# A change to a kernel

A Trainium2 kernel in raw Bass. Each change is traced through the code before it is run; then its result is given, and at the end why.

## The inputs

From the reference program:

~~~python
D_MODEL = 1024
BATCH = 1
SEQ = 512
DEPTH = 2
N_EVEN = (DEPTH + 1) // 2
N_ODD = DEPTH // 2
D_FF = 2816
POOL_WINDOWS = (2, 4, 8, 16)
POOL_GROUPS = len(POOL_WINDOWS)
POOL_DIM = D_MODEL // 2
POOL_GROUP_DIM = POOL_DIM // POOL_GROUPS
MLA_HEADS = 8
QK_NOPE_DIM = D_MODEL // 16
QK_ROPE_DIM = D_MODEL // 32
QK_HEAD_DIM = QK_NOPE_DIM + QK_ROPE_DIM
V_HEAD_DIM = D_MODEL // 16
Q_LORA_RANK = 3 * D_MODEL // 8
KV_LORA_RANK = D_MODEL // 4
ROPE_THETA = 10000.0
Q_BLOCK = 128
MIX_IN_EVEN = POOL_DIM + Q_LORA_RANK + KV_LORA_RANK + QK_ROPE_DIM
MIX_OUT_EVEN = POOL_DIM + MLA_HEADS * V_HEAD_DIM
CONV_DIM = D_MODEL
CONV_WIDTH = 3
NORM_EPS = 1e-6
DEPTH_2 = 1
MIX_WIDTH = D_MODEL
FNET_WIDTH = MIX_WIDTH // 2
FNET_GROUPS = 4
FNET_GROUP_DIM = FNET_WIDTH // FNET_GROUPS
HEAD_DIM = 64
N_Q_HEADS = (MIX_WIDTH - FNET_WIDTH) // HEAD_DIM
N_KV_HEADS = 2
GQA_GROUP = N_Q_HEADS // N_KV_HEADS
ATTN_WIDTH = N_Q_HEADS * HEAD_DIM
KV_WIDTH = N_KV_HEADS * HEAD_DIM
GRID_W = 64
def setup_inputs(seed=0):
    out = dict(first_inputs(seed))
    for name, value in second_inputs(seed + 1).items():
        if name != "x":
            out[name + "_2"] = value
    return out
def setup_inputs(seed=0):
    import zlib
    import numpy as np
    out = dict(_drawn_inputs(seed))
    spreads = {}
    factors = {'a_q_a_norm': 8.0,
     'a_kv_a_norm': 5.697,
     'a_q_head_norm': 8.0,
     'a_k_head_norm': 8.0,
     'ffn1_norm_2': 4.35,
     'mix_norm_2': 3.957,
     'fnet_b_2': 29.45,
     'q_norm_2': 8.0,
     'k_norm_2': 8.0,
     'ffn2_norm_2': 4.732}
    for name, (base, spread) in spreads.items():
        noise = np.random.default_rng([zlib.crc32(name.encode()), seed]).standard_normal(out[name].shape)
        drawn = base * np.exp(spread * noise) if base else spread * noise
        out[name] = __import__('jax').numpy.asarray(drawn.astype(out[name].dtype))
    for name, factor in factors.items():
        out[name] = (out[name] * factor).astype(out[name].dtype)
    return out
~~~

## The kernel

This version passes the check below. Parts that the changes do not touch are left out, as marked.

~~~python
from collections import namedtuple
from contextlib import ExitStack
import numpy as np
import concourse.bass as bass
from concourse import mybir
from concourse.alu_op_type import AluOpType as ALU
F = mybir.dt.float32
R = mybir.dt.float32r
ACT = mybir.ActivationFunctionType
AX = mybir.AxisListType.X
T = 512
D = 1024
KT = D // 128
# ... lines 14 to 20 left out
BLOCKED = 12
PLAIN_KS = (*range(BLOCKED), 20, 21)
# ... lines 23 to 39 left out
HERE = "here"
# ... lines 41 to 50 left out
class Waits:
    def __init__(self, e, counting):
        self.e, self.counting, self.seen = e, counting, {}
    def wait_ge(self, event, name):
        if name is HERE:
            value = event.n
        elif isinstance(name, int):
            value = name
        elif self.counting:
            value = event.value.get(name, 1)
        else:
            value = event.value[name]
        if value > self.seen.get(event, 0):
            self.seen[event] = value
            self.e.wait_ge(event.sem, value)
class Counting:
    def wait_ge(self, *a, **k):
        return self
# ... lines 69 to 74 left out
def rows_of(w, k0, k1, n0, n1):
    return w[k0:k1, n0:n1].rearrange("(k p) n -> p k n", p=min(128, k1 - k0))
def chunks(w, k0, k1, n0, n1, per=None):
# ... lines 78 to 80 left out
    for k in range(k0, k1, per * 128):
# ... lines 82 to 92 left out
def chunks_rest(wg, wu, parts):
    f = wg.shape[1]
    n = f - GROUPED
    return [([(0, (0, n), 0, rows_of(wg, k0, k1, GROUPED, f)), (0, (n, 2 * n), 0, rows_of(wu, k0, k1, GROUPED, f))],
             2 * n, (k1 - k0) // 128) for k0, k1 in parts]
def chunks_ffn(s, wg, wu, wd):
    got = chunks_rest(wg, wu, FIRST if s == 1 else REST)
    for n0 in range(0, GROUPED, 512):
        blocks = {}
        for kh in range(2):
            for name, w, k0 in (("B11", wg, 0), ("B12", wu, 0), ("B21", wg, 512), ("B22", wu, 512)):
                k = k0 + 256 * kh
                blocks[name, kh] = ([(0, (0, 512), 0, rows_of(w, k, k + 256, n0, n0 + 512))], 512, 2)
        got.append((s, n0 == 0, blocks))
    for t0, t1, per in DOWN:
        if t0 == 4:
            blocks = {}
            for kh in range(2):
                for name, k0, n0 in (("B11", 0, 0), ("B12", 0, 512), ("B21", 512, 0), ("B22", 512, 512)):
                    k = 128 * BLOCKED + k0 + 256 * kh
                    blocks[name, kh] = ([(0, (0, 512), 0, rows_of(wd, k, k + 256, n0, n0 + 512))], 512, 2)
            got.append((s, None, blocks))
        got += chunks(wd, 0, 128 * BLOCKED, 128 * t0, 128 * t1, per) + chunks(wd, GROUPED, wd.shape[0], 128 * t0, 128 * t1)
# ... lines 116 to 122 left out
def plan(stream):
# ... lines 124 to 138 left out
    for c in stream:
# ... lines 140 to 154 left out
        for name in UNITS:
            for kh in range(2):
                b11, b12, b21, b22 = (("raw", raw[b, kh]) for b in ("B11", "B12", "B21", "B22"))
                part = ("part", kh + (2 if first is None else 0))
                source, total = {
                    "t1": (b12, (b11, b12, None) if first is None or first and s in ADDED_FIRST else (b12, b11, ALU.add)), "t2": (part, (b22, b12, ALU.add)),
                    "t3": (b11, (part, b11, ALU.subtract)), "t4": (part, (b21, part, ALU.add if first and kh else None)),
# ... lines 162 to 170 left out
def weight_stream(a):
# ... lines 172 to 174 left out
    for n0, n1 in ((0, 256), (256, 512), (896, 1024), (1024, 1184), (512, 768), (768, 896)):
        got += chunks(wi, 0, D, n0, n1, 8 if n1 - n0 == 128 else 4)
# ... lines 177 to 183 left out
    for k0 in (0, 512):
        for n0 in range(256 if k0 == 0 else 0, D, 256):
            got += chunks(a["a_w_out"][0], k0, k0 + 512, n0, n0 + 256)
    for s, w, l in ((3, "ffn2", 0), (4, "ffn1", 1)):
        got += chunks_ffn(s, a[w + "_w_gate"][l], a[w + "_w_up"][l], a[w + "_w_down"][l])
    for m in range(KT):
        for part in (1, 2, 0):
            n0 = part * D + m * 128
            got += chunks(a["c_w_in"][0], 0, D, n0, n0 + 128, 8)
    got += chunks_down(a["c_w_out"][0], D)
    got += chunks_ffn(6, a["ffn2_w_gate"][1], a["ffn2_w_up"][1], a["ffn2_w_down"][1])
    got += chunks_ffn(7, a["ffn1_w_gate_2"], a["ffn1_w_up_2"], a["ffn1_w_down_2"])
    for n0, n1 in ((1024, 1280), (512, 1024), (0, 256), (256, 512)):
        got += chunks(a["w_in_2"], 0, D, n0, n1)
# ... lines 198 to 200 left out
    for k0 in (0, 512):
        for n0 in range(0, D, 256):
            got += chunks(a["w_out_2"], k0, k0 + 512, n0, n0 + 256)
    got += chunks_ffn(9, a["ffn2_w_gate_2"], a["ffn2_w_up_2"], a["ffn2_w_down_2"])
    return got
def build(nc, a, out):
    ctx = ExitStack()
    with ctx:
# ... lines 209 to 211 left out
        def sb(name, shape, dt):
# ... lines 213 to 215 left out
            return nc.alloc_sbuf_tensor_at(name, shape, dt, offset=at)
        mm, whi, act, wlo, dve, pool = (Event(sem(n)) for n in ("mm", "whi", "act", "wlo", "dve", "pool"))
# ... lines 218 to 221 left out
        turned_in = [Event(sem(f"turned_in{m}")) for m in range(6)]
        X = sb("X", [128, KT, T], F)
        Xh_at = -(-(place[0] - 128) // 256) * 256 + 128
        Xh = sb("Xh", [128, KT, T], R)
        Xl_at = -(-(place[0] - 128) // 256) * 256 + 128
        Xl = sb("Xl", [128, KT, T], R)
        raw = [sb(f"raw{i}", [128, CAP], F) for i in PLAIN]
        wh = [sb(f"wh{i}", [128, CAP], R) for i in PLAIN]
        wl = [sb(f"wl{i}", [128, CAP], R) for i in PLAIN]
# ... lines 231 to 234 left out
        identR = sb("identR", [128, 128], R)
        onesR = sb("onesR", [128, 128], R)
        maskR = sb("maskR", [128, 128], R)
# ... lines 238 to 241 left out
        sq_at = -(-(place[0] - 128) // 256) * 256 + 128
# ... lines 243 to 246 left out
        diag = sb("diag", [128, 2, T], R)
        r4h = sb("r4h", [128, 4], R)
        r4l = sb("r4l", [128, 4], R)
# ... lines 250 to 258 left out
            return par[:, c:c + n]
        ident = col("ident", 0, 128)
        loads, units, release, sums_before, sum_behind, adds, group_loads = plan(weight_stream(a))
        stage_at = -(-(stage_base - 128) // 256) * 256 + 128
        def at(name, shape, dt, offset):
            return nc.alloc_sbuf_tensor_at(name, shape, dt, offset=stage_at + offset)
        H = at("H", [128, 22, 4, 128], F, 0)
        Hrest = at("Hrest", [128, 4, 256], F, 20 * 2048)
        Qf = [at(f"Qf{j}", [128, 4, 256], F, 16384 + 4096 * j) for j in range(3)]
        Hl = at("Hl", [128, 22, T], R, 0)
        Sf = [at(f"Sf{j}", [128, 4, 256], F, 4096 * j) for j in range(4)]
        Sh = [at(f"Sh{j}", [128, 4, 256], R, 45056 + 8192 * j) for j in range(4)]
        Sl = [at(f"Sl{j}", [128, 4, 256], R, 49152 + 8192 * j) for j in range(4)]
        part = [at(f"part{j}", [128, CAP], F, 77824 + 4096 * j) for j in range(2)]
        part += [at("part2", [128, CAP], F, 90112), nc.alloc_sbuf_tensor_at("part3", [128, CAP], F, offset=acc_at)]
        totals = part
        Dh = [nc.alloc_sbuf_tensor_at(f"Dh{j}", [128, 4, 256], R, offset=Xh_at + 4096 * j) for j in range(4)]
        Df = [nc.alloc_sbuf_tensor_at(f"Df{j}", [128, 4, 256], F, offset=Xl_at + 4096 * j) for j in range(4)]
        Dl = [nc.alloc_sbuf_tensor_at(f"Dl{j}", [128, 4, 256], R, offset=Xl_at + 4096 * j) for j in range(4)]
        wh.append(at("wh3", [128, CAP], R, 86016))
        wl.append(at("wl3", [128, CAP], R, 90112))
        raw += [at(f"raw{i}", [128, CAP], F, 94208 + 4096 * (i - 3)) for i in range(3, N_RAW)]
        Hh0, Hh16, Hh20 = at("Hh0", [128, 16, T], R, 45056), at("Hh16", [128, 4, T], R, 77824), at("Hh20", [128, 2, T], R, 86016)
        fin = at("fin", [128, KT, T], F, 94208)
        fsq = at("fsq", [128, T], F, 94208 + 16384)
        fdiag = [b[:, 0:T // 2] for b in sq]
        U1 = nc.alloc_sbuf_tensor_at("U1", [128, 2, T], F, offset=sq_at)
        U2 = nc.alloc_sbuf_tensor_at("U2", [128, 2, T], F, offset=rb_at)
        U3 = nc.alloc_sbuf_tensor_at("U3", [128, 2, T], F, offset=diag_at)
        squares3 = at("squares3", [128, 4, 4, 128], F, 45056 + 16384)
        squares5 = at("squares5", [128, 4, 4, 128], F, 77824)
        squares4 = nc.alloc_sbuf_tensor_at("squares4", [128, 2, 4, 128], F, offset=acc_at)
        def squares(m):
            return {3: squares3, 4: squares4, 5: squares5}[m][:, :, :, :] if m > 2 else H[:, 4 * m + 8:4 * m + 12, :, :]
        def block_moves(s, m):
            spans = [slice(32 * i, 32 * i + 32) for i in range(4)]
            for j in spans:
                for i in spans:
                    if m != 4:
                        k = 4 * min(m, 4)
                        yield H[j, k:k + 4, :, i], squares(m)[i, :, :, j]
                    else:
                        whole = (FFN[s][0] - GROUPED - j.start + 127) // 128
                        yield H[j, 20:20 + whole, :, i], squares4[i, 0:whole, :, j]
        def move_of(k):
            return 4 if k >= 20 else 5 if k >= 16 else k // 4
        def Hh(k):
            return Hh0[:, k, :] if k < 16 else Hh16[:, k - 16, :] if k < 20 else Hh20[:, k - 20, :]
        def source_of(n):
            where, i = units[n].source
            return (raw[loads[i].slot] if where == "raw" else part[i])[:, 0:units[n].nk * units[n].width]
        def part_of(n, bufs):
            return bufs[units[n].slot][:, 0:units[n].nk * units[n].width]
# ... lines 312 to 314 left out
        aRB = sb("a_RB", [128, 10, T], R)
        aQT = [sb(f"a_QT{i}", [128, 2, T], R) for i in range(2)]
        aKT = [sb(f"a_KT{i}", [128, 2, T], R) for i in range(2)]
        aV = sb("a_V", [128, 4, 8, 2, 64], R)
# ... lines 319 to 339 left out
        Y = [sb(n, [128, KT, T], R) for n in ("c_Yh", "c_Yl")]
# ... lines 341 to 343 left out
        gRB = sb("g_RB", [128, 8, T], R)
        gKT = sb("g_KT", [128, 2, 2, T], R)
        gV = sb("g_V", [128, 4, 2, 2, 64], R)
        gABh, gABl = (sb(n, [128, 4, 4, 128], R) for n in ("g_ABh", "g_ABl"))
        gQS = sb("g_QS", [128, 8, T], R)
        gfold = [sb(f"g_fold{i}", [128, T + 2], F) for i in range(2)]
        gZ = [sb(n, [128, 4, 128], R) for n in ("g_Zh", "g_Zl")]
# ... lines 351 to 390 left out
        def turned(m, k):
# ... lines 392 to 431 left out
        def tensor_program(e, w):
# ... lines 433 to 504 left out
            def last_tile(s, half):
# ... lines 506 to 531 left out
                for part, (q0, q1) in enumerate(HALVES):
                    name = ("down", s, 7, part)
                    bank = take(LAST[part][0], name)
                    for i, k in enumerate(PLAIN_KS):
# ... lines 536 to 539 left out
                        if k == 21 and half:
                            mm2(bank[:, q0:q1], h[:, kk, :], l[:, kk, :], Hh(k)[:, q0:q1], True, name)
                        else:
                            mm3(bank[:, q0:q1], h[:, kk, :], l[:, kk, :], Hh(k)[:, q0:q1], Hl[:, k, q0:q1], k == 0, k == 21,
# ... lines 544 to 573 left out
                        ready(k + kk)
                        sl = slice(128 * t, 128 * t + 128)
                        names = [("rest", s, t)] if last else []
                        if (kk, t) == order[-1]:
                            names.append(("used", u))
                        mm3(into[t][:, 0:2 * n], Xh[:, k + kk, sl], Xl[:, k + kk, sl], h[:, kk, :], l[:, kk, :],
                            k + kk == 0, last, *names)
                    k += nk
                    if hooks:
                        hooks.pop(0)()
            def product(s, g, into, name, lh, ll, kh0, column, start, amid=nothing):
                for kh in range(2):
                    u, h, l, _ = chunk()
                    for kk in range(2):
                        k, end = kh0 + 2 * kh + kk, kh == 1 and kk == 1
                        for i in range(2):
                            sl = slice(column + 128 * i, column + 128 * i + 128)
                            names = [("used", u)] if kk and i else []
                            if end and i:
                                names.append((name, s, g))
                            mm3(into[:, i, :], lh[:, k, sl], ll[:, k, sl], h[:, kk, :], l[:, kk, :],
                                start and kh == 0 and kk == 0, end, *names, again=not start)
                    if kh == 0:
                        amid()
            def blocked(s):
                a, b, d, x = pairs_of(s)
                def inputs(k0, q0):
                    def parts(k):
                        w.wait_ge(act, ("hh", s, k0 + k))
                        w.wait_ge(dve, ("hl", s, k0 + k))
                        return Hh(k0 + k)[:, q0:q0 + 256], Hl[:, k0 + k, q0:q0 + 256]
                    return parts
                def sums(j):
                    def parts(k):
                        w.wait_ge(act, ("Dh", s, j))
                        w.wait_ge(dve, ("Dl", s, j))
                        return Dh[j][:, k, :], Dl[j][:, k, :]
                    return parts
                def turned_product(p, name, parts, start=True):
                    into = take_pair(p, (name, s))
                    for kh in range(2):
                        u, h, l, _ = chunk()
                        for kk in range(2):
                            rh, rl = parts(2 * kh + kk)
                            for f in range(4):
                                fresh = start and f % 2 == 0 and kh == 0 and kk == 0
                                names = [("used", u)] if kk and f == 3 else []
                                if kh and kk and f == 3:
                                    names.append((name, s))
                                sl, q = slice(128 * f, 128 * f + 128), slice(256 * (f % 2), 256 * (f % 2) + 256)
                                o, again = into[:, f // 2, q], not fresh
                                e.matmul(o, l[:, kk, sl], rh, start=fresh, stop=True, skip_group_check=again)
                                e.matmul(o, h[:, kk, sl], rl, start=False, stop=True, skip_group_check=True)
                                i = e.matmul(o, h[:, kk, sl], rh, start=False, stop=True, skip_group_check=True)
                                if names:
                                    i.then_inc(mm.up(*names), 1)
                turned_product(a, "dA", inputs(BLOCKED, 0))
                turned_product(x, "dE", sums(2))
                turned_product(b, "dB", sums(1))
                turned_product(d, "dD", sums(0))
                turned_product(b, "dB2", inputs(BLOCKED + 4, 256))
                turned_product(a, "dA2", inputs(BLOCKED + 4, 0), False)
                turned_product(x, "dE2", sums(3), False)
                mm.also(("dused", s))
            def ffn(s):
                rest(s)
                def made(j):
                    w.wait_ge(act, ("Sh", s, j))
                    w.wait_ge(dve, ("Sl", s, j))
                a, b, d, x = pairs_of(s)
                for g in range(5):
                    product(s, g, take_pair(a, ("A", s, g)), "A", Xh, Xl, 0, 0, True,
                            stats(s, stat_bank(s))[0] if g == 0 and s == 1 else nothing)
                    made(2)
                    product(s, g, take_pair(x, ("E", s, g)), "E", Sh[2], Sl[2], 0, 0, True)
                    made(1)
                    product(s, g, take_pair(b, ("B", s, g)), "B", Sh[1], Sl[1], 0, 0, True)
                    made(0)
                    product(s, g, take_pair(d, ("D", s, g)), "D", Sh[0], Sl[0], 0, 0, True)
                    product(s, g, take_pair(b, ("B2", s, g)), "B2", Xh, Xl, 4, 256, True)
                    product(s, g, take_pair(a, ("A2", s, g)), "A2", Xh, Xl, 4, 0, False)
                    made(3)
                    product(s, g, take_pair(x, ("E2", s, g)), "E2", Sh[3], Sl[3], 0, 0, False)
                mm.also(("xused", s))
                half = last_block(s) < 128
                for t0, t1, _ in DOWN if s < 9 else DOWN[0:-1]:
                    if t0 == 4:
                        blocked(s)
                    into = [take(down_bank(s, t), ("down", s, t)) for t in range(t0, t1)]
# ... lines 663 to 725 left out
            def attention(m, prepare, fill):
# ... lines 727 to 744 left out
                def output(h, part):
# ... lines 746 to 751 left out
                    w.wait_ge(act, ("turned", s, 4 * h + 1 + 2 * part))
                    w.wait_ge(dve, ("turned", s, 4 * h + 1 + 2 * part))
                    for j in js:
                        q0 = max(lo, 128 * j) if m.causal else lo
# ... lines 756 to 758 left out
                        e.matmul(bank[:, q0:hi], v, m.PTl[:, j, q0:hi], start=j == 0, stop=False)
                        i = e.matmul(bank[:, q0:hi], v, m.PTh[:, j, q0:hi], start=False, stop=j == js[-1])
# ... lines 761 to 816 left out
            def mixer_mla(s):
# ... lines 818 to 826 left out
                mm.also(("xused", s))
# ... lines 828 to 840 left out
                def latents(k0, kt, t):
                    sl = slice(t * 128, t * 128 + 128)
                    for k in range(k0, k0 + kt):
                        w.wait_ge(act, ("lat", s, k))
                        w.wait_ge(dve, ("lat", s, k))
                    return [(aRB[:, k, sl], aRB[:, 5 + k, sl]) for k in range(k0, k0 + kt)]
# ... lines 847 to 894 left out
            def mixer_conv(s):
# ... lines 896 to 900 left out
                mm.also(("xused", s))
# ... lines 902 to 905 left out
            def mixer_fnet(s):
                hooks = [nothing, *stats(s, 3, 4)]
                ready = x_ready(s)
                for blk, width in enumerate((256, 512)):
                    into = [4 * (1 - blk) + t for t in range(4)]
                    k0 = 0
                    while k0 < KT:
                        n, h, l, nk = chunk()
                        for t in range(4):
                            sl = slice(t * 128, t * 128 + 128)
                            if k0 == 0:
                                into[t] = take(into[t], ("tok", s, blk, t))
                            for k in range(nk):
                                kk = k0 + k
# ... lines 920 to 924 left out
                        k0 += nk
# ... lines 926 to 929 left out
                mm.also(("xused", s))
# ... lines 931 to 998 left out
        def scalar_program(e, w):
# ... lines 1000 to 1016 left out
            def use(chunks=1):
                for _ in range(chunks):
                    used[0] += 1
                    while split[0] < len(units) and split[0] - units[split[0]].ahead < used[0]:
                        high()
# ... lines 1022 to 1039 left out
            def copy(dst, src, *names, scale=1.0):
                e.activation(dst, src, ACT.Copy, scale=scale).then_inc(act.up(*names), 1)
# ... lines 1042 to 1053 left out
            def residual(s, kt, gain):
                for t0, t1, per in DOWN if s < 9 else DOWN[0:-1]:
                    if t0 > 0 or s == 5:
                        use(-(-kt // per))
                    for t in range(t0, t1):
                        if gain:
                            x_high(s, t, gain, "xused", s)
# ... lines 1061 to 1067 left out
            def hidden_high(s, k):
                rows = last_block(s) if k == 21 else 128
                w.wait_ge(mm, (("D", "B", "E", "E2", "E2", "E2")[k // 4], s, 4))
                w.wait_ge(turned_in[move_of(k)], ("turned", s, move_of(k)))
                if k == 8:
                    w.wait_ge(turned_in[3], ("turned", s, 3))
                copy(Hh(k)[0:rows, :], H[0:rows, k, :, :].rearrange("p t q -> p (t q)"), ("hh", s, k))
# ... lines 1075 to 1086 left out
            def ffn(s):
# ... lines 1088 to 1110 left out
                for g in range(5):
                    for u in range(14):
# ... lines 1113 to 1117 left out
                                w.wait_ge(mm, ("rest", s, t))
                                w.wait_ge(pool, ("r4", s))
                                e.activation(U2[:, t // 2, 256 * (t % 2):256 * (t % 2) + n], banks[rest_bank(s, t)][:, 0:n],
                                             ACT.Silu, scale=r4[s % 2][:, t:t + 1]).then_inc(act.up(("rest", s, t)), 1)
                        if u == 2 and g == 0:
                            w.wait_ge(dve, ("S3", s))
                            copy(Sh[0][:, :, :], Sf[0][:, :, :], ("Sh", s, 0))
                        if u == 3:
                            w.wait_ge(mm, ("A", s, g))
                            w.wait_ge(dve, ("gated", s, g))
                            copy(U2[:, :, :], pairs[pairs_of(s)[0]][:, :, :], ("U1", s, g), ("read", ("A", s, g)))
                        if u == 5 and g == 0:
                            w.wait_ge(dve, ("S4", s))
                            copy(Sh[3][:, :, :], Sf[3][:, :, :], ("Sh", s, 3))
                        if u == 10:
                            silu_late(s, g)
                        if u in (10, 11, 12) and g == 4:
                            for k in PLAIN_KS[2 * u - 20:2 * u - 18]:
                                hidden_high(s, k)
                if s == 1:
                    constants()
                for p in range(14):
                    if p in (0, 4, 8, 12):
# ... lines 1141 to 1159 stand in the diff
                        w.wait_ge(mm, ("dA", s))
                        copy(U2[:, :, :], pairs[pairs_of(s)[0]][:, :, :], ("dU1", s), ("read", ("dA", s)))
                for t in range(4):
                    use()
                    output(s, t, gain)
                for t0, t1, _ in DOWN[2:] if s < 9 else DOWN[2:-1]:
                    if t0 > 4:
                        use(3)
                    for t in range(t0, t1):
                        output(s, t, gain)
            def attention(m, prepare, fill):
                s = m.s
                def exponentials(k):
                    n, P = m.cols(k), m.P[k % len(m.P)]
                    w.wait_ge(dve, ("nb", s, k))
                    if k >= len(m.P):
                        w.wait_ge(mm, ("turn", s, k - len(m.P)))
                    elif not m.causal:
                        w.wait_ge(mm, ("kt", s, 1))
                        w.wait_ge(pool, ("tok", s, 1, 3))
                    e.activation(P[:, 0:n], banks[bank_of["score", s, k]][:, 0:n], ACT.Exp, **exp_args(m, k),
                                 accum_out=m.L[:, k:k + 1]).then_inc(act.up(("exp", s, k), ("read", ("score", s, k))), 1)
                def normalise(k):
# ... lines 1183 to 1188 left out
                def turned_high(k):
                    w.wait_ge(mm, ("turn", s, k))
                    w.wait_ge(mm, ("out", s, k // 4 - 1, k % 4 // 2) if k >= 4 else ("ahead", s))
                    copy(turned(m, k)[0], banks[bank_of["turn", s, k]][:, 0:m.cols(k)].rearrange("p (c q) -> p c q", q=128),
                         ("turned", s, k))
                def put(h):
                    rows, g = m.q_rows(h), 4 + h // 2
                    w.wait_ge(mm, ("out", s, h, 1))
                    w.wait_ge(mm, ("xused", s))
# ... lines 1198 to 1233 left out
            def mixer_mla(s):
# ... lines 1235 to 1267 left out
                w.wait_ge(act, HERE)
                e.activation(akrs[:, :, :], akrm[:, :, :], ACT.Square).then_inc(act.up(("krs", s)), 1)
                use()
                w.wait_ge(mm, ("xused", s))
# ... lines 1272 to 1333 left out
            def mixer_fnet(s):
# ... lines 1335 to 1384 left out
                w.wait_ge(mm, ("xused", s))
# ... lines 1386 to 1423 left out
            for part, (q0, q1) in enumerate(HALVES):
                w.wait_ge(dve, ("x", 9, 7, part))
                e.activation(fsq[:, q0:q1], X[:, 7, q0:q1], ACT.Square).then_inc(act.up(("fsq", part)), 1)
# ... lines 1427 to 1431 left out
        def vector_program(e, w):
# ... lines 1433 to 1437 left out
            def add(n):
# ... lines 1439 to 1444 left out
                w.wait_ge(dve, HERE)
                e.tensor_tensor(half_of(units[n].source), half_of(a), half_of(b), op).then_inc(dve.up(("t", n)), 1)
            def low():
# ... lines 1448 to 1456 left out
                e.tensor_tensor(part_of(n, wl), source_of(n), part_of(n, wh).bitcast(F), ALU.subtract).then_inc(
# ... lines 1458 to 1460 left out
            def use(chunks=1):
                for _ in range(chunks):
                    used[0] += 1
                    while split[0] < len(units) and split[0] - units[split[0]].ahead < used[0]:
                        low()
            def tt(dst, a, b, op, *names):
                e.tensor_tensor(dst, a, b, op).then_inc(dve.up(*names), 1)
# ... lines 1468 to 1474 left out
            def add_square(dst, *names):
# ... lines 1476 to 1478 left out
                w.wait_ge(dve, HERE)
# ... lines 1480 to 1486 left out
            def x_low(s, t, gain, *free):
# ... lines 1488 to 1490 left out
                stt(Xl[:, t, :], X[:, t, :], col(gain, t), Xh[:, t, :].bitcast(F), ALU.mult, ALU.subtract, ("xl", s, t))
# ... lines 1492 to 1500 left out
            def norm(s, b=6):
                variance(small[s % 2], b, D, ("stat", s), ("var", s))
# ... lines 1503 to 1505 left out
                for i, part in enumerate((r4h, r4l)):
                    w.wait_ge(dve, HERE)
                    tt(diag[:, i, :].rearrange("p (t q) -> p t q", t=4), bc(ident, 1, [128, 4, 128]),
                       bc(part[:, :].bitcast(F), 2, [128, 4, 128]), ALU.mult, ("diag", s))
                    if i == 0:
                        tt(r4l[:, :], r4[s % 2][:, :], r4h[:, :].bitcast(F), ALU.subtract)
# ... lines 1512 to 1520 left out
            def residual(s, tile_bank, kt, factor, gain):
                for t0, t1, per in DOWN if s < 9 else DOWN[0:-1]:
                    if t0 > 0 or s == 5:
                        use(-(-kt // per))
                    for t in range(t0, t1):
# ... lines 1526 to 1528 left out
                        if gain:
                            x_low(s, t, gain, "xused", s)
                        x_square(s, t)
            def hidden_low(s, k):
                rows = last_block(s) if k == 21 else 128
                dst = Hl[:, k, :] if rows == 128 else Hh(k)[rows:2 * rows, :]
                w.wait_ge(act, ("hh", s, k))
                tt(dst, H[0:rows, k, :, :].rearrange("p t q -> p (t q)"), Hh(k)[0:rows, :].bitcast(F), ALU.subtract,
                   ("hl", s, k))
            def turn_squares(s, m, *ks):
# ... lines 1539 to 1541 left out
                for k in ks:
                    e.transpose(squares(m)[:, k, :, :], H[:, 4 * min(m, 4) + k, :, :]).then_inc(dve.up(("squares", s, m)), 1)
# ... lines 1544 to 1548 left out
            def gate(s, g, first):
                for i in range(2):
                    t = first + i
                    h = H[:, 4 * g:4 * g + 4, t, :]
# ... lines 1553 to 1563 left out
            def last_sum(s, g):
                x = pairs[pairs_of(s)[3]]
                w.wait_ge(mm, ("E2", s, g))
                tt(hidden(g, 0), blocks(x), blocks(U2), ALU.subtract, ("C12", s, g), ("read", ("E2", s, g)))
            def hidden(g, first):
                return H[:, 4 * g:4 * g + 4, first:first + 2, :].rearrange("p k t f -> p t k f")
            def blocks(ap):
                return ap[:, :, :].rearrange("p t (k f) -> p t k f", k=4)
            def ffn(s):
# ... lines 1573 to 1580 left out
                tt(Sf[2][:, :, :], Qf[1][:, :, :], Sf[2][:, :, :], ALU.subtract, ("S1", s))
                use()
                w.wait_ge(act, ("Sh", s, 2))
                tt(Sl[2][:, :, :], Sf[2][:, :, :], Sh[2][:, :, :].bitcast(F), ALU.subtract, ("Sl", s, 2))
                w.wait_ge(dve, ("S1", s))
                w.wait_ge(act, ("first half", s))
                tt(Sf[1][:, :, :], Qf[0][:, :, :], Sf[2][:, :, :], ALU.subtract, ("N2", s))
                for t in late_squares(s):
                    x_square(s - 1, t)
                if s not in SUMMED_LATE:
                    variance(small[s % 2], stat_bank(s), D, ("stat", s), ("var", s))
                use()
                w.wait_ge(act, ("Sh", s, 1))
                tt(Sl[1][:, :, :], Sf[1][:, :, :], Sh[1][:, :, :].bitcast(F), ALU.subtract, ("Sl", s, 1))
                use()
                if s in SUMMED_LATE:
                    variance(small[s % 2], stat_bank(s), D, ("stat", s), ("var", s))
                a, b, d, x = (pairs[p] for p in pairs_of(s))
                for g in range(5):
                    for u in range(14):
                        if u == 1 and g > 0:
                            gate(s, g - 1, 0)
                        if u == (5 if g == 0 else 6):
                            w.wait_ge(act, ("U1", s, g))
                            w.wait_ge(mm, ("B", s, g))
                            tt(U2[:, :, :], U2[:, :, :], b[:, :, :], ALU.subtract, ("U2", s, g), ("read", ("B", s, g)))
                        if u == 8:
                            w.wait_ge(mm, ("D", s, g))
                            w.wait_ge(dve, ("U2", s, g))
                            tt(U3[:, :, :], d[:, :, :], U2[:, :, :], ALU.add, ("U3", s, g), ("read", ("D", s, g)))
                            w.wait_ge(mm, ("E", s, g))
                            w.wait_ge(dve, ("U3", s, g))
                            for m in {2: (0,), 3: (1,), 4: (2,)}.get(g, ()):
                                w.wait_ge(turned_in[m], ("turned", s, m))
                            tt(hidden(g, 2), blocks(x), blocks(U3), ALU.subtract, ("C22", s, g), ("read", ("E", s, g)))
# ... lines 1616 to 1620 left out
                        use()
                        if u == 0 and g == 0:
                            gate_rest(s, f - GROUPED, (0, 1, 2, 3))
                        if u == 1 and g == 0:
                            tt(Sf[0][:, :, :], Qf[0][:, :, :], Qf[1][:, :, :], ALU.subtract, ("S3", s))
                        if u == 2 and g == 0:
                            w.wait_ge(act, ("Sh", s, 0))
                            tt(Sl[0][:, :, :], Sf[0][:, :, :], Sh[0][:, :, :].bitcast(F), ALU.subtract, ("Sl", s, 0))
                        if u == 3 and g == 0:
                            w.wait_ge(act, ("other half", s))
                            w.wait_ge(dve, ("N2", s))
                            tt(Sf[3][:, :, :], Qf[2][:, :, :], Sf[1][:, :, :], ALU.subtract, ("S4", s))
                        if u == 5 and g == 0:
                            w.wait_ge(act, ("Sh", s, 3))
                            tt(Sl[3][:, :, :], Sf[3][:, :, :], Sh[3][:, :, :].bitcast(F), ALU.subtract, ("Sl", s, 3))
                        if u in (2, 3) and 0 < g < 4:
                            turn_squares(s, g - 1, 2 * u - 4, 2 * u - 3)
                        if u in (4, 5) and g == 4:
                            turn_squares(s, 3, 2 * u - 8, 2 * u - 7)
                        if u == 0 and g == 1:
                            turn_rest_squares(s, f - GROUPED)
                        if u == 11:
                            gate(s, g, 2)
# ... lines 1644 to 1649 stand in the diff
                        gate(s, 4, 0)
                    if p in (0, 4, 8, 12):
                        use()
                    for k in PLAIN_KS[CONVERTED[p]:CONVERTED[p + 1]]:
# ... lines 1654 to 1667 stand in the diff
                        ("read", ("down", s, t)))
                def output(t):
                    if gain:
                        x_low(s, t, gain, "dused", s)
                    x_square(s, t)
                def onto(f0, q0, source, factor, *names):
# ... lines 1674 to 1699 stand in the diff
                for u in range(14):
                    if u == 6:
                        w.wait_ge(act, ("dU1", s))
                        w.wait_ge(mm, ("dB", s))
                        tt(U2[:, :, :], U2[:, :, :], b[:, :, :], ALU.subtract, ("dU2", s), ("read", ("dB", s)))
                    if u == 8:
                        w.wait_ge(mm, ("dD", s))
                        w.wait_ge(dve, ("dU2", s))
                        tt(U3[:, :, :], d[:, :, :], U2[:, :, :], ALU.add, ("dU3", s), ("read", ("dD", s)))
                        w.wait_ge(mm, ("dE", s))
                        onto(4, 256, x, 0.5, ("read", ("dE", s)))
                    if u == 9:
                        onto(4, 256, U3, -0.5)
                        onto(0, 256, U3, 0.5)
                    if u == 10:
                        w.wait_ge(mm, ("dB2", s))
                        onto(0, 256, b, 0.5, ("read", ("dB2", s)))
                    if u == 11:
                        onto(4, 0, U2, -0.5)
                    use()
                w.wait_ge(mm, ("dA2", s))
                onto(0, 0, a, 0.5, ("read", ("dA2", s)), *(("x", s, t) for t in range(4)))
                w.wait_ge(mm, ("dE2", s))
# ... lines 1723 to 1732 left out
            def attention(m, prepare, fill, scales):
# ... lines 1734 to 1738 left out
                def bias(k):
                    scales(k)
                    w.wait_ge(dve, HERE)
                    ts(m.nb[:, k:k + 1], m.mx[:, k:k + 1], asc[:, k % 4, k // 4:k // 4 + 1], None, ALU.mult, None, ("nb", s, k))
                def turned_low(k):
                    dh, dl = turned(m, k)
                    w.wait_ge(act, ("turned", s, k))
                    tt(dl, banks[bank_of["turn", s, k]][:, 0:m.cols(k)].rearrange("p (c q) -> p c q", q=128), dh.bitcast(F),
                       ALU.subtract, ("turned", s, k), ("read", ("turn", s, k)))
                def put(h):
# ... lines 1749 to 1751 left out
                    tt(low, bank[0:64, :], Xh[rows, g, :].bitcast(F), ALU.subtract)
                    w.wait_ge(dve, HERE)
# ... lines 1754 to 1800 left out
            def mixer_mla(s):
# ... lines 1802 to 1820 left out
                def pooling():
                    for g in range(4):
                        u, ends = ups[g], [aT1, aT2]
                        src = u
                        for k in range(g + 1):
# ... lines 1826 to 1828 left out
                            w.wait_ge(dve, HERE)
# ... lines 1830 to 1833 left out
                        w.wait_ge(dve, HERE)
                        tt(dst[:, 16:32], src[:, 16:32], col("inv", 16 * g, 16), ALU.mult)
                        w.wait_ge(dve, HERE)
                        tt(dst[:, 16:32], dst[:, 16:32], u[:, 16:32], ALU.subtract)
                        stt(dst[:, 32:528], src[:, 32:528], 1.0 / (2 << g), u[:, 32:528], ALU.mult, ALU.subtract,
# ... lines 1839 to 1843 left out
                        tt(buf[:, 1, :], dst[:, 16:528], buf[:, 0, :].bitcast(F), ALU.subtract, ("pooled", s, g))
# ... lines 1845 to 1849 left out
                def latent(n, b):
# ... lines 1851 to 1858 left out
                    w.wait_ge(dve, HERE)
                    stt(aRB[:, 5 + n, :], z[:, :], g, aRB[:, n, :].bitcast(F), ALU.mult, ALU.subtract, ("lat", s, n))
# ... lines 1861 to 1898 left out
                for g in range(4):
                    w.wait_ge(act, ("ch", s, g))
                    stt(Xl[:, g, :], banks[g][:, :], col("pscale", g), Xh[:, g, :].bitcast(F), ALU.mult, ALU.subtract,
# ... lines 1902 to 1908 left out
                for c in range(2):
                    use()
                    hs = slice(4 * c, 4 * c + 4)
                    for t in range(4):
# ... lines 1913 to 1915 left out
                        stt(aV[:, t, hs, 1, :], v4[:, :, 64:128], ar4[1][:, t:t + 1], aV[:, t, hs, 0, :].bitcast(F), ALU.mult,
                            ALU.subtract, ("v", s, t), ("read", ("kv", s, c, t)))
                    w.wait_ge(dve, HERE)
                    tt(avk[:, :, hs], assk[:, :, hs], bc(assr[:, :], 2, [128, 4, 4]), ALU.add)
                    w.wait_ge(dve, HERE)
# ... lines 1921 to 1929 left out
                def queries(g):
                    h0, nh = QGROUPS[g]
                    hs = slice(h0, h0 + nh)
                    for t in range(4):
# ... lines 1934 to 1939 left out
                        if t == 3:
                            w.wait_ge(dve, HERE)
                            tt(avq[:, :, hs], assq[:, :, hs], bc(ar2q[:, :], 2, [128, 4, nh]), ALU.mult)
                            w.wait_ge(dve, HERE)
# ... lines 1944 to 1959 left out
                def prepare(k):
# ... lines 1961 to 1965 left out
                    if which == 0:
                        tt(buf[0:96, 1, :], bank[0:96, :], buf[0:96, 0, :].bitcast(F), ALU.subtract, ("q", s, h),
                           ("read", ("qt", s, h)))
                    else:
                        stt(buf[0:96, 1, :], bank[0:96, :], agcol[0:96, 0:1], buf[0:96, 0, :].bitcast(F), ALU.mult,
                            ALU.subtract, ("k", s, h), ("read", ("kt", s, h)))
# ... lines 1972 to 1978 left out
            def mixer_conv(s):
                begin(s)
                r = rb[s % 2][:, :]
                for m in range(KT):
# ... lines 1983 to 1997 left out
                    w.wait_ge(dve, HERE)
                    tt(u[:, 2:], u[:, 2:], h[:, :], ALU.mult)
                    w.wait_ge(dve, HERE)
                    ts(y[:, :], u[:, 0:T], c0, None, ALU.mult, None)
                    w.wait_ge(dve, HERE)
                    stt(y[:, :], u[:, 1:T + 1], c1, y[:, :], ALU.mult, ALU.add)
                    w.wait_ge(dve, HERE)
# ... lines 2005 to 2007 left out
                    w.wait_ge(dve, HERE)
                    tt(y[:, :], g[:, :], y[:, :], ALU.mult, ("y", s, m))
                    w.wait_ge(act, ("yh", s, m))
                    w.wait_ge(dve, HERE)
                    tt(Y[1][:, m, :], y[:, :], Y[0][:, m, :].bitcast(F), ALU.subtract, ("yl", s, m))
                residual(s, lambda t: (6 + t) % 8 if t < 6 else t - 2, KT, 1.0, "ffn2_1")
            def mixer_fnet(s):
# ... lines 2015 to 2037 left out
                for blk in range(2):
                    if blk:
                        use(4)
                    for t in range(4):
                        bank, product = banks[4 * (1 - blk) + t], ("tok", s, blk, t)
                        if blk == 0:
# ... lines 2044 to 2046 left out
                            stt(gV[:, t, :, 1, :], v2, r1[:, t:t + 1], gV[:, t, :, 0, :].bitcast(F), ALU.mult, ALU.subtract,
# ... lines 2048 to 2058 left out
                    if blk == 0:
                        w.wait_ge(dve, HERE)
# ... lines 2061 to 2064 left out
                w.wait_ge(dve, HERE)
                tt(gvq[:, :, :], gssq[:, :, :], bc(gr2[:, :], 2, [128, 4, 8]), ALU.mult)
                w.wait_ge(dve, HERE)
                ts(gvq[:, :, :], gvq[:, :, :], 1.0 / 64, EPS, ALU.mult, ALU.add, ("vq", s))
                ts(gr8[:, :], r1[:, :], 0.125, None, ALU.mult, None)
                def minus(dst, src, hi, act_name, product, *names):
                    w.wait_ge(act, act_name)
                    tt(dst, src, hi.bitcast(F), ALU.subtract, ("read", product), *names)
                w.wait_ge(act, ("rb", s))
                def fold(g):
# ... lines 2075 to 2082 left out
                    w.wait_ge(dve, HERE)
                    tt(half[:, 0:256], Z[:, 0:256], Z[:, 512:256:-1], ALU.add)
                    tt(half[:, 256:512], Z[:, 0:256], Z[:, 512:256:-1], ALU.subtract, ("fold", s, g))
                def folded_low(g):
# ... lines 2087 to 2089 left out
                    tt(gRB[:, 4 + g, :], gP[g][:, :], gRB[:, g, :].bitcast(F), ALU.subtract)
                    tt(gZ[1][:, g, 0:1], gfold[g % 2][:, 256:257], gZ[0][:, g, 0:1].bitcast(F), ALU.subtract, ("u", s, g))
# ... lines 2092 to 2132 left out
                def mixed_low(g):
                    w.wait_ge(act, ("ch", s, g))
                    stt(Xl[:, g, :], banks[bank_of["mixed", s, g]][:, :], col("fb", g), Xh[:, g, :].bitcast(F), ALU.add,
                        ALU.subtract, ("cl", s, g), ("read", ("mixed", s, g)))
# ... lines 2137 to 2155 left out
            for t in range(KT):
                w.wait_ge(x_in[t], 16)
                w.wait_ge(act, ("xh", 0, t))
                stt(Xl[:, t, :], X[:, t, :], gain0[:, t:t + 1], Xh[:, t, :].bitcast(F), ALU.mult, ALU.subtract,
# ... lines 2160 to 2171 left out
            def last_norm(part):
                w.wait_ge(mm, ("stat", 10, part))
                ts(small[part][:, 0:2], banks[LAST[part][1]][:, 0:2], 1.0 / D, EPS, ALU.mult, ALU.add, ("var", 10, part))
# ... lines 2175 to 2192 left out
        def gpsimd_program(e, w):
# ... lines 2194 to 2196 left out
            def tt(dst, a, b, op, *names):
                e.tensor_tensor(dst, a, b, op).then_inc(pool.up(*names), 1)
# ... lines 2199 to 2299 left out
            def mixer_fnet(s):
# ... lines 2301 to 2313 left out
                for blk in range(2):
# ... lines 2315 to 2320 left out
                    if blk == 0:
                        inverse_root(grk[:, :, :], gvk[:, :, :], [4, 2], ("rk", s), ("vk", s))
                        w.wait_ge(dve, ("rk", s))
                        w.wait_ge(pool, HERE)
# ... lines 2325 to 2342 left out
        def sync_program(e, w):
            for event in (*raw_in, *x_in, *turned_in, par_in, gain_in, out_in):
                event.n = 0
            def fetch(n):
# ... lines 2347 to 2353 left out
                for row, (c0, c1), k0, src in moves:
                    dst = raw[r][row:row + src.shape[0], 0:nk * width].rearrange("p (k n) -> p k n", n=width)
                    e.dma_start(dst[:, k0:k0 + src.shape[1], c0:c1], src).then_inc(raw_in[r].sem, 16)
                    raw_in[r].n += 16
                raw_in[r].also(("w", n))
            def moves(s, m):
                w.wait_ge(dve, ("squares", s, m))
                for dst, src in block_moves(s, m):
                    e.dma_start(dst, src).then_inc(turned_in[m].sem, 16)
                    turned_in[m].n += 16
                    turned_in[m].also(("turned", s, m))
# ... lines 2365 to 2397 left out
            for part, (q0, q1) in enumerate(HALVES):
                for t in ((0, 2, 4, 6), (2, 0, 4, 6))[part]:
                    w.wait_ge(pool if t == 0 and part == 1 else dve, ("fin", t + 1, part))
                    e.dma_start(out[t * 128:(t + 2) * 128, q0:q1].rearrange("(k p) n -> p k n", p=128),
                                fin[:, t:t + 2, q0:q1]).then_inc(out_in.sem, 16)
# ... lines 2403 to 2452 left out
def kernel(**inputs):
    import concourse.bacc as _bacc
    from concourse.bass_utils import run_bass_kernel_spmd as _run
    x = {k: np.asarray(v) for k, v in inputs.items()}
# ... lines 2457 to 2487 left out
    out = nc.dram_tensor("out_0", (D, T), F, kind="ExternalOutput").ap()
# ... lines 2489 to 2491 left out
~~~

## The check

Each version is built for the chip and then run in the instruction-level simulator with its race detector on. The run must end, and the outputs must be finite and agree with the reference within bounds. A version can fail by a data race, a semaphore race, a deadlock, NaN or inf, wrong values, a read of memory that it has not written, or a refusal by the build. The simulator fills memory that was never written with NaN and refuses most reads of bytes that still belong to an earlier tile.

## Change 1, to the kernel above

~~~diff
--- before.py
+++ after.py
@@ -1141,19 +1141,22 @@
                         use()
                     for k in PLAIN_KS[CONVERTED[p]:CONVERTED[p + 1]]:
                         hidden_high(s, k)
+                    if p == 8:
+                        for k in range(BLOCKED, BLOCKED + 4):
+                            hidden_high(s, k)
+                w.wait_ge(dve, ("D", s, 0))
+                copy(Dh[0][:, :, :], Df[0][:, :, :], ("Dh", s, 0))
                 w.wait_ge(dve, ("h", s, 4))
                 use()
                 for j in (2, 1):
                     w.wait_ge(dve, ("D", s, j))
                     copy(Dh[j][:, :, :], Df[j][:, :, :], ("Dh", s, j))
                 use()
-                for j in (0, 3):
-                    w.wait_ge(dve, ("D", s, j))
-                    copy(Dh[j][:, :, :], Df[j][:, :, :], ("Dh", s, j))
-                for k0 in (BLOCKED, BLOCKED + 4):
-                    use()
-                    for k in range(k0, k0 + 4):
-                        hidden_high(s, k)
+                w.wait_ge(dve, ("D", s, 3))
+                copy(Dh[3][:, :, :], Df[3][:, :, :], ("Dh", s, 3))
+                use(2)
+                for k in range(BLOCKED + 4, BLOCKED + 8):
+                    hidden_high(s, k)
                 for u in range(14):
                     use()
                     if u == 3:
@@ -1644,6 +1647,14 @@
                         if u in (11, 12, 13) and g == 4:
                             for k in PLAIN_KS[2 * u - 22:2 * u - 20]:
                                 hidden_low(s, k)
+                def inputs(k0, q0):
+                    return H[:, k0:k0 + 4, :, :].rearrange("p k t q -> p k (t q)")[:, :, q0:q0 + 256]
+                def difference(j, x, y):
+                    w.wait_ge(dve, HERE)
+                    tt(Df[j][:, :, :], x, y, ALU.subtract, ("D", s, j))
+                def difference_low(j):
+                    w.wait_ge(act, ("Dh", s, j))
+                    tt(Dl[j][:, :, :], Df[j][:, :, :], Dh[j][:, :, :].bitcast(F), ALU.subtract, ("Dl", s, j))
                 for p in range(14):
                     if p == 0:
                         last_sum(s, 4)
@@ -1654,14 +1665,14 @@
                         hidden_low(s, k)
                     if p < 2:
                         turn_squares(s, 5, 2 * p, 2 * p + 1)
-                def inputs(k0, q0):
-                    return H[:, k0:k0 + 4, :, :].rearrange("p k t q -> p k (t q)")[:, :, q0:q0 + 256]
-                def difference(j, x, y):
-                    w.wait_ge(dve, HERE)
-                    tt(Df[j][:, :, :], x, y, ALU.subtract, ("D", s, j))
-                def difference_low(j):
-                    w.wait_ge(act, ("Dh", s, j))
-                    tt(Dl[j][:, :, :], Df[j][:, :, :], Dh[j][:, :, :].bitcast(F), ALU.subtract, ("Dl", s, j))
+                    if p in (9, 10):
+                        for k in (2 * p - 18, 2 * p - 17):
+                            hidden_low(s, BLOCKED + k)
+                    if p == 11:
+                        w.wait_ge(turned_in[3], ("turned", s, 3))
+                        w.wait_ge(mm, ("xused", s))
+                        difference(0, inputs(BLOCKED, 0), inputs(BLOCKED, 256))
+                difference_low(0)
                 def add_down(t):
                     w.wait_ge(mm, ("down", s, t))
                     stt(X[:, t, :], banks[down_bank(s, t)][:, :], 0.5, X[:, t, :], ALU.mult, ALU.add, ("x", s, t),
@@ -1674,26 +1685,20 @@
                     view = X[:, f0:f0 + 4, q0:q0 + 256]
                     w.wait_ge(dve, HERE)
                     stt(view, source[:, :, :].rearrange("p b (f q) -> p (b f) q", f=2), factor, view, ALU.mult, ALU.add, *names)
-                for m in (3, 5):
-                    w.wait_ge(turned_in[m], ("turned", s, m))
-                w.wait_ge(mm, ("xused", s))
+                w.wait_ge(turned_in[5], ("turned", s, 5))
                 difference(2, inputs(BLOCKED, 256), inputs(BLOCKED + 4, 256))
                 difference(1, inputs(BLOCKED, 0), Df[2][:, :, :])
                 for t in range(2):
                     add_down(t)
                 use()
-                difference(0, inputs(BLOCKED, 0), inputs(BLOCKED, 256))
                 difference(3, inputs(BLOCKED + 4, 0), Df[1][:, :, :])
                 use()
-                for j, k0 in ((2, BLOCKED), (1, BLOCKED + 2)):
-                    difference_low(j)
-                    for k in (k0, k0 + 1):
-                        hidden_low(s, k)
-                use()
-                for j, k0 in ((0, BLOCKED + 4), (3, BLOCKED + 6)):
-                    difference_low(j)
-                    for k in (k0, k0 + 1):
-                        hidden_low(s, k)
+                difference_low(2)
+                difference_low(1)
+                use()
+                difference_low(3)
+                for k in range(BLOCKED + 4, BLOCKED + 8):
+                    hidden_low(s, k)
                 use()
                 for t in range(2, 4):
                     add_down(t)
~~~

### Trace

1. The diff, hunk by hunk.
 - Scalar, p loop: at p == 8, `hidden_high(s, k)` for k = 12..15 (BLOCKED = 12). These calls move up from after the loop.
 - Scalar, after the loop: the copy to Dh[0] moves ahead of `("h", s, 4)`. Dh[3] is then copied alone, `use(2)` replaces two `use()`, and hidden_high follows for k = 16..19.
 - Vector, definitions: `inputs`, `difference` and `difference_low` move above the p loop, text unchanged.
 - Vector, p loop: p = 9 runs hidden_low for 12 and 13, and p = 10 for 14 and 15. p = 11 waits `turned_in[3]` and `xused`, then runs `difference(0, inputs(BLOCKED, 0), inputs(BLOCKED, 256))`. `difference_low(0)` follows the loop.
 - Vector, tail: only `turned_in[5]` is waited for, then D2, D1, D3, lows 2, 1, 3, and hidden_low for 16..19.

2. Scalar, p == 8. hidden_high for k = 12..15 waits on mm `("E2", s, 4)` (k // 4 = 3) and `turned_in[3]` (move_of gives 3). The destination Hh0[12..15] starts at stage offset 45056 + 12*2048 = 69632 and ends at 77824. That is Sh[3] (69632) and Sl[3] (73728), whose last readers are the E2 products. squares3 covers 61440 to 69632 and does not touch it. The E2 wait for g = 4 frees these bytes.

3. Can that earlier wait lock up? E2 of g = 4 comes before the down tiles on the tensor queue. Vector already runs `last_sum(s, 4)` at p = 0, which waits for the same E2, and k = 8 already waits for turned 3. Move 3 is fed by turn_squares(s, 3, ...) at u = 4, 5 of g = 4, earlier on Vector. Both conditions arrive without anything from p = 8 onward, so no cycle starts here.

4. Dh[0] and the overlay on X. Dh sits at Xh_at and Df/Dl at Xl_at. Df[0] is written at p = 11 after `w.wait_ge(mm, ("xused", s))`, so the readers of Xl are done. Scalar's Dh[0] copy waits for `("D", s, 0)`, which follows that wait, so the readers of Xh are done too. Scalar reaches the copy after its own p = 13 use(), and Vector posts D0 at p = 11. `difference_low(0)` then waits for Dh[0]. Scalar needs only D0 for it, so the pair advances.

5. Use counts. Scalar tail before: one, one, then two in the k0 loop, total 4. Now: one, one, `use(2)`, total 4. Vector tail before: after add_down, after D3, between the two low loops, after the second, total 4. Now: after add_down, after D3, after low 1, after hidden_low 16..19, total 4. The unit streams stay in step.

6. Vector, p = 9 and 10: which bytes does hidden_low write? It has `dst = Hl[:, k, :] if rows == 128 else ...`, and rows is 128 for k = 12..15. The allocations are `H = at("H", [128, 22, 4, 128], F, 0)` and `Hl = at("Hl", [128, 22, T], R, 0)`. Both begin at stage offset 0, and one k is 4*128*4 = 2048 bytes in H and 512*4 = 2048 bytes in Hl. So Hl[:, 12, :] occupies 24576 to 26624, exactly H[:, 12, :, :]. The subtraction is in place: H[12] becomes H[12] - Hh[12], the low remainder. Scalar's read of H[12] is ordered before it by `w.wait_ge(act, ("hh", s, k))`.

7. Who reads H[12..15] afterwards? At p = 9, H[12] and H[13] become remainders; at p = 10, H[14] and H[15] do. At p = 11 `inputs(BLOCKED, 0)` gives `H[:, 12:16, :, :]`, columns 0..255, and `inputs(BLOCKED, 256)` gives columns 256..511. D0 is therefore the difference of two remainders, not of hidden values. Does any line restore H[12..15]? Move 3 is the only DMA writing those rows, and hidden_high(12) already waited for it to be complete, so it cannot come later. Nothing printed refills them.

8. The tail. D2 = `inputs(12, 256)` - `inputs(16, 256)` now takes a remainder for its first term, so it is about -H[16..19] in the second half. D1 = `inputs(12, 0)` - D2 is off likewise, and D3 = `inputs(16, 0)` - D1 inherits the error. In the removed order D2, D1, D0 and D3 all came before `hidden_low(s, k)` for k = 12, 13, which is how the in-place write was safe. H[16..19] keeps that order: its hidden_low calls stay after D2 and D3.

9. Is it a race as well? The overwrite and the later reads are both on Vector, and `difference` begins with `w.wait_ge(dve, HERE)`, which waits for all earlier Vector increments. The Trainium skill says a same-engine read after write needs such a semaphore; it is present, so the read is ordered and steadily returns the remainder. The bytes are written and finite, so neither NaN nor an unwritten read arises.

10. Does the error reach the output? turned_product "dE" uses sums(2), "dB" sums(1), "dD" sums(0) and "dE2" sums(3), while "dA" uses Hh/Hl of 12..15, which are right. The blocked scheme needs the products of the sums to cancel against dA and dB2. With the full-size terms of H[12..15] missing from the sums, `onto(...)` adds wrong blocks with factors 0.5 and -0.5 into X, in every ffn. That is an error of the order of the hidden values, far above rounding.

11. Other places. Dropping `turned_in[3]` from the tail is covered by p = 11, and `xused` likewise. Low 1 overwrites Df[1] after D3 has read it in Vector order, as before. No operand changes type, memory or shape, so the build has no new objection.

12. Weighing: waits, counts and overlays close without a cycle. The one fault is certain on every schedule: hidden_low(12..15) destroys H[12..15] in place before D0, D2 and D1 read it. The run is expected to end with finite outputs that disagree with the reference.

Verdict before the run: it gives wrong values (chance of passing: 3 in 100).

### Result

The version read memory that it had not written, or went out of bounds.

~~~text
RuntimeError: Attempt to read data for sbuf tensor H_83 (id: 40) accessed memory that's potentially conflicting with
  - Hl_88 (line 264, 
~~~

## Trying a fix

Step 7 of the trace found this fault. H_83 (id 40) is `H`, read by `inputs(BLOCKED, 0)`; Hl_88, with line 264, is `Hl`, written over those rows at p = 9 and 10. The rest is cut. The low parts must follow D0, D2 and D1.

~~~diff
--- before.py
+++ after.py
@@ -1666,7 +1666,4 @@
                     if p < 2:
                         turn_squares(s, 5, 2 * p, 2 * p + 1)
-                    if p in (9, 10):
-                        for k in (2 * p - 18, 2 * p - 17):
-                            hidden_low(s, BLOCKED + k)
                     if p == 11:
                         w.wait_ge(turned_in[3], ("turned", s, 3))
@@ -1694,4 +1691,6 @@
                 difference(3, inputs(BLOCKED + 4, 0), Df[1][:, :, :])
                 use()
+                for k in range(BLOCKED, BLOCKED + 4):
+                    hidden_low(s, k)
                 difference_low(2)
                 difference_low(1)
~~~

All four differences now read `H[12..15]` or its results before `Hl` takes those rows, and rows 16 to 19 keep their order. The early high parts and D0 stay. No `use` count or space changes. "dA" waits for the low parts, which need only scalar's p = 8 copies, so no cycle appears. The remaining risk is a hidden race in the early `Hh` or `Dh[0]` writes; their printed waits seem sufficient. Chance of passing: 88 in 100.

The patched version passed the check.

The pass confirms that restoring the later place of the low parts ends the refusal. It is a cure: D0, D2 and D1 read whole hidden values (not run on a chip). The early high copies and D0 stay; the early low parts are given up. The forecast's "which need only scalar's p = 8 copies" is false: in Vector's order they also stand behind D2, D3 and `add_down`, hence behind `turned_in[5]` and down tiles 0 and 1.

## Why change 1 failed

The deciding rule is the check's: bytes last written through one tensor are refused to most reads through another, even where the read is ordered. In the original kernel all four differences preceded the `hidden_low` calls for 12 to 15, so no later read of those rows went through `H` before they were written through `H` again.

A chip would be harmed (not run): the reads are ordered, so the sums would be built from remainders instead of hidden values.

The trace in hindsight. Steps 6 to 8 hold and decide the case. Step 9 went wrong: "The bytes are written and finite, so neither NaN nor an unwritten read arises." It treated finite, ordered data as enough for the read to be accepted, and step 12 then forecast wrong outputs.

The check as stated also "refuses most reads of bytes that still belong to an earlier tile". That stops the run at the read, before any output is compared. Step 6 had already set down both allocations, so asking which name last wrote the bytes would have given the right outcome.

Step 10's wrong blocks in X are what the arithmetic would give without that refusal (not run). Step 4 has a false detail: it speaks of Scalar's "own p = 13 use()", but the loop calls `use()` only under `if p in (0, 4, 8, 12):`, so the last one is at p = 12. Its conclusion does not depend on this, and the patched version, which keeps the early `Dh[0]` copy, passed.

To carry over. When a conversion that writes in place through an overlaid tensor is moved earlier, list every read of those bytes through the original name that comes after the conversion and before the next write through that name. In this simulator most such reads are refused at once, even if ordered and finite, so the refusal then comes ahead of wrong values.
